# A change to a kernel

A Trainium2 kernel in raw Bass. Each change is traced through the code before it is run; then its result is given, and at the end why.

## The inputs

From the reference program:

~~~python
D_MODEL = 1024
BATCH = 1
SEQ = 128
DEPTH = 2
DEC_BATCH = 1
DEC_SEQ = 256
PAST_LEN = 128
GRID_W = 64
N_ATTN_LAYERS = (DEPTH + 1) // 2
N_HYENA_LAYERS = DEPTH // 2
MLA_HEADS = 8
Q_RANK = 384
KV_RANK = 128
NOPE_DIM = 64
ROPE_DIM = 32
V_DIM = 64
QK_DIM = NOPE_DIM + ROPE_DIM
ROPE_THETA = 10000.0
NA_HEADS = 8
NA_HEAD_DIM = 64
NA_KH = 8
NA_KW = 16
NA_KBW = 2 * NA_KW
NA_WIDTH = NA_HEADS * NA_HEAD_DIM
ATTN_IN = Q_RANK + KV_RANK + ROPE_DIM + 3 * NA_WIDTH
ATTN_OUT = MLA_HEADS * V_DIM + NA_WIDTH
Q_BLOCK = 128
HY_ORDER = 2
HY_BANDS = 8
HY_EMB = 1 + 2 * HY_BANDS
HY_FF = 64
HY_SHORT = 3
HY_TARGET = 1e-2
HY_FAST_DECAY = 0.3
HY_SLOW_DECAY = 1.5
HY_MOD_SHIFT = 0.05
N_GROUPS = 4
EXPERTS_PER_GROUP = 8
N_EXPERTS = N_GROUPS * EXPERTS_PER_GROUP
TOP_K = 2
D_EXPERT = 256
EPS = 1e-6
NEG_INF = -1e30
kernel_name = 'hybrid_mla_natten_hyena_hmoe_step'
~~~

The reference program's inputs, by name, type and shape:

~~~text
x_prompt: float32 [1, 128, 1024]
x_sample: float32 [1, 256, 1024]
cache_mla_ckv: float32 [1, 1, 128, 128]
cache_mla_krope: float32 [1, 1, 128, 32]
cache_na_k: float32 [1, 1, 128, 8, 64]
cache_na_v: float32 [1, 1, 128, 8, 64]
c: float32 [1, 1024]
c_ctx: float32 [1024]
ada_w: float32 [2, 1024, 6144]
ada_b: float32 [2, 6144]
norm_mix: float32 [2, 1024]
norm_ffn: float32 [2, 1024]
attn_w_in: float32 [1, 1024, 2080]
mla_q_norm: float32 [1, 384]
mla_kv_norm: float32 [1, 128]
mla_w_q_up: float32 [1, 384, 768]
mla_w_kv_up: float32 [1, 128, 1024]
mla_q_gain: float32 [1, 96]
mla_k_gain: float32 [1, 96]
na_q_gain: float32 [1, 64]
na_k_gain: float32 [1, 64]
na_rpb: float32 [1, 8, 15, 31]
attn_w_out: float32 [1, 1024, 1024]
hy_w_in: float32 [1, 1024, 3072]
hy_b_in: float32 [1, 3072]
hy_conv_w: float32 [1, 3, 3072]
hy_conv_b: float32 [1, 3072]
hy_filt_w1: float32 [1, 17, 64]
hy_filt_b1: float32 [1, 64]
hy_filt_freq: float32 [1, 2, 64]
hy_filt_w2: float32 [1, 64, 64]
hy_filt_b2: float32 [1, 64]
hy_filt_w3: float32 [1, 64, 4096]
hy_skip: float32 [1, 2, 1024]
hy_w_out: float32 [1, 1024, 1024]
moe_w_group: float32 [2, 1024, 4]
moe_b_group: float32 [2, 4]
moe_w_router: float32 [2, 1024, 32]
moe_b_router: float32 [2, 32]
moe_w_gate: float32 [2, 32, 1024, 256]
moe_w_up: float32 [2, 32, 1024, 256]
moe_w_down: float32 [2, 32, 256, 1024]
~~~

## The kernel

This version passes the check below. Parts that the changes do not touch are left out, as marked.

~~~python
import math
from contextlib import ExitStack
import numpy as np
import concourse.bass as bass
from concourse import mybir
F32 = mybir.dt.float32
I32 = mybir.dt.int32
ALU = mybir.AluOpType
ACT = mybir.ActivationFunctionType
AX = mybir.AxisListType.X
P = 128
D = 1024
KC = D // P
SEQ, DEC = 128, 256
T = (SEQ + DEC) // P
NTOK = T * P
PAST = 128
NH = 8
QR, KVR, NOPE, ROPE, VD = 384, 128, 64, 32, 64
QK = NOPE + ROPE
NAD = 64
NAW = NH * NAD
WIN0 = QR + KVR + ROPE
GRID_W, ROWS = 64, DEC // 64
# ... lines 25 to 27 left out
NG, EPG = 4, 8
NE = NG * EPG
# ... lines 30 to 36 left out
MSLOT = 4608
ESLOT = 6144
RING = 0
RW = RING + 3 * MSLOT
# ... lines 41 to 43 left out
MODO = HTO + T * D
WORK = MODO + 6 * D
# ... lines 46 to 50 left out
MROWO = CTO + 256
# ... lines 52 to 104 left out
class Signal:
    def __init__(self, sem):
        self.sem, self.count = sem, 0
    def by(self, ins, i):
        assert i == self.count, (i, self.count)
        self.count += 1
        ins.then_inc(self.sem, 1)
    def at(self, eng, i):
        eng.wait_ge(self.sem, i + 1)
# ... lines 114 to 116 left out
    def by(self, ins, i):
        self.whole.by(ins, i * self.step + self.offset)
    def at(self, eng, i):
        self.whole.at(eng, i * self.step + self.offset)
class Chain:
    def __init__(self, eng, sem):
        self.eng, self.sem, self.n = eng, sem, 0
    def __call__(self, ins):
        self.n += 1
        ins.then_inc(self.sem, 1)
        self.eng.wait_ge(self.sem, self.n)
def build(nc, a, stage=99):
    ctx = ExitStack()
    with ctx:
        sb = ctx.enter_context(nc.sbuf_tensor("arena", [P, TOTAL], F32))
        ps = ctx.enter_context(nc.psum_tensor("banks", [P, 8, 512], F32))
        mod_d = nc.dram_tensor("mod_rows", (2, 2, 6 * D), F32).ap()
        names = {}
        def sig(name):
            if name not in names:
                names[name] = Signal(ctx.enter_context(nc.semaphore(name)))
            return names[name]
# ... lines 139 to 147 left out
        def sem(name):
            return ctx.enter_context(nc.semaphore(name))
        def v(off, *dims):
            n = int(np.prod(dims))
            ap = sb[:, off:off + n]
            if len(dims) == 2:
                return ap.rearrange("p (a b) -> p a b", a=dims[0])
            if len(dims) == 3:
                return ap.rearrange("p (a b c) -> p a b c", a=dims[0], b=dims[1])
            if len(dims) == 4:
                return ap.rearrange("p (a b c d) -> p a b c d", a=dims[0], b=dims[1], c=dims[2])
            return ap
        def bc(ap, n, at=1):
# ... lines 161 to 171 left out
        ident, upper, ones = tab[:, 0:128], tab[:, 128:256], tab[:, 256:384]
# ... lines 173 to 177 left out
        mrow = v(MROWO, 6, P)
# ... lines 179 to 183 left out
        negmax, rsum = st[:, 88:96], st[:, 96:104]
# ... lines 185 to 191 left out
        def item(n, *dims):
            return v(RING + (n % 3) * MSLOT, *dims)
        def expert(s):
            o = RING + s * ESLOT
            gu = v(o, 2, KC, DE)
            return gu, v(o + 2 * KC * DE, 2, D)
        QT, KT = v(WORK, NH, NTOK), v(WORK + 3072, NH, NTOK + PAST)
        NQT, NKT = v(WORK + 7168, 4, NTOK), v(WORK + 8704, 4, NTOK + PAST)
        V = v(MODO, 4, D)
        bias = v(RW, 2, NH, ROWS, GRID_W)
# ... lines 202 to 209 stand in the diff
        qg, kg = v(RW + 10368, QK), v(RW + 10464, QK)
        lat = v(HO, 3, WIN0)
        cin = v(HO + 3 * WIN0, KVR + ROPE)
        sq = v(HO + 1792, 768)
        rt = v(HO + 2560, 2, NH, 32)
        OT = hT
        gain = v(WORK + 10176, D)
        junk = v(WORK + D, D)
        items0 = ([("ada", 0, n) for n in range(4)] + [("win", i) for i in range(4)] + [("up",)]
                  + [("ada", 0, n) for n in range(4, 12)] + [("ada", 1, n) for n in range(12)]
                  + [("out", 0), ("out", 1)])
        items1 = [("hyin", i) for i in range(6)] + [("w3",), ("hyout", 0), ("hyout", 1)]
        items = items0 + items1
        number = {k: n for n, k in enumerate(items)}
        ndma = {"ada": 2, "up": 2, "w3": 3}
        loads = [0, 0, 0]
        landed = {}
        for n, k in enumerate(items):
# ... lines 228 to 233 left out
        down_free = [sem(f"down_free{i}") for i in range(4)]
# ... lines 235 to 244 left out
        place, owner, turn = {}, [None] * 8, [0]
        def open_(pe, kind, i, freed_by, bank=None):
            b = turn[0] % 8 if bank is None else bank
            turn[0] += 1
            for name, j in owner[b] or ():
                sig(name).at(pe, j)
            owner[b] = freed_by
            place[kind, i] = b
            return ps[:, b, :]
        def close(mm, kind, i):
            sig("psum_" + kind).by(mm, i)
        def read(eng, kind, i):
            sig("psum_" + kind).at(eng, i)
            return ps[:, place[kind, i], :]
        units = ([("nq", t) for t in range(3)] + [("nk", t) for t in range(3)]
# ... lines 260 to 262 left out
        for kind, t in units[:6] + [("nv", t) for t in range(3)] + units[6:]:
# ... lines 264 to 266 left out
        n = 0
        for kind, t in units + [("ck", 3)]:
            for j in range(2 if kind in "qk" else 1):
                uT[kind, t, j] = n
# ... lines 271 to 280 stand in the diff
        def router_off():
            return WORK + 6400
        def steps_of(eng, e):
            return (eng.value_load(tbi[0:1, bass.ds(e, 1)], min_val=1, max_val=MAXPER),
                    eng.value_load(tbi[0:1, bass.ds(e + NE, 1)], min_val=0, max_val=MAXSTEPS))
# ... lines 286 to 339 left out
        def _(pe):
            def mm(out, lhsT, rhs, start=True, stop=True):
                return pe.matmul(out, lhsT, rhs, start=start, stop=stop, skip_group_check=True)
            def arrived(k):
                pe.wait_ge(item_loaded[number[k] % 3], landed[k])
                return number[k]
            def used(ins, k):
                sig("item_used").by(ins, number[k])
            def ada(l, n, bank=None):
                i = arrived(("ada", l, n))
                w = item(i, KC, 512)
                brow = v(RING + (i % 3) * MSLOT + 4096, 512)
                o = open_(pe, "ada", l * 12 + n, [("ada_row", l * 12 + n)], bank)
                for k in range(KC):
                    for g in range(4):
                        mm(o[32 * g:32 * g + 32, 0:P], cT[:, k, :], w[:, k, g * P:(g + 1) * P], k == 0, False)
                for g in range(4):
                    last = mm(o[32 * g:32 * g + 32, 0:P], ones[0:1, 0:32], brow[0:1, g * P:(g + 1) * P], False, True)
                close(last, "ada", l * 12 + n)
# ... lines 359 to 365 stand in the diff
                    name, i = evicted(u, t, j)
                    sig(name).at(pe, i)
            def scaled_transposes(u):
                for t in range(T):
                    sig("xdiag").at(pe, u // 2 * 3 + t)
                    for j in range(2):
                        i = (u * 3 + t) * 2 + j
                        o = open_(pe, "hT", i, [evicted(u, t, j)], 2 + t * 2 + j if u == 0 else None)
                        for k in range(4):
                            c = slice((4 * j + k) * P, (4 * j + k + 1) * P)
                            last = mm(o[:, k * P:(k + 1) * P], x[:, t, c], xdiag[:, t, :])
                        close(last, "hT", i)
            def transposes(u, tiles=range(T)):
                for t in tiles:
                    sig("h").at(pe, u // 2 * 3 + t)
                    for j in range(2):
                        i = (u * 3 + t) * 2 + j
                        o = open_(pe, "hT", i, [evicted(u, t, j)])
                        for k in range(4):
                            last = pe.transpose(o[:, k * P:(k + 1) * P], h[:, t, 4 * j + k, :], ident)
# ... lines 386 to 396 left out
            def attention():
# ... lines 398 to 429 left out
                def turn_unit(kind, t):
# ... lines 431 to 437 left out
                    for j in range(2 if kind in "qk" else 1):
                        i = uT[kind, t, j]
                        o = open_(pe, "uT", i, [("uT", i)])
                        for b in range(4):
                            if kind in "qk":
                                hd = 4 * j + b
# ... lines 444 to 447 left out
                def turn_latents(t):
                    o = open_(pe, "latT", t, [("latT", t)])
                    if t < T:
                        sig("lat").at(pe, t)
                        for c in range(4):
                            last = pe.transpose(o[:, c * P:(c + 1) * P], lat[:, t, c * P:(c + 1) * P], ident)
                    else:
                        last = pe.transpose(o[:, 3 * P:4 * P], cin[:, 0:KVR], ident)
                    close(last, "latT", t)
                produce("nq", 0)
                for n, (kind, t) in enumerate(units):
                    if n + 1 < len(units):
                        if units[n + 1] == ("q", 0):
# ... lines 461 to 465 left out
                        produce(*units[n + 1])
                    if n in at_unit:
                        ada(*at_unit[n])
# ... lines 469 to 515 stand in the diff
                pe.wait_ge(route_loaded, 80 * (l + 1))
                for t in range(T):
                    transposes(u, (t,))
                    hT_ready(u, t)
                    for k in range(KC):
                        last = mm(o_logit[:, t * 36:(t + 1) * 36], hT[:, k, t * P:(t + 1) * P], WR[:, k, :], k == 0, k == KC - 1)
                close(last, "logit", l)
                sig("choice").at(pe, l)
                both = v(WORK + 6832 + 480, T, NE)
                o = open_(pe, "rank", l, [("pos", l)])
                for t in range(T):
                    for s in range(t + 1):
                        last = mm(o[:, t * NE:(t + 1) * NE], upper if s == t else ones, both[:, s, :], s == 0, s == t)
                close(last, "rank", l)
                o = open_(pe, "count", l, [("count", l)])
                for t in range(T):
                    last = mm(o[0:NE, 0:P], both[:, t, :], ones, t == 0, t == T - 1)
                close(last, "count", l)
# ... lines 534 to 607 left out
                def four_experts(r, first):
                    n, b = steps_of(pe, r * 4)
                    for s in range(4):
                        pe.wait_ge(gu_loaded[s], (r + 1) * 32 + l * 32 * (NE // 4))
# ... lines 612 to 623 left out
                        pe.wait_ge(down_loaded[s], (r + 1) * 16 + l * 16 * (NE // 4))
# ... lines 625 to 784 left out
            o = open_(pe, "gains", 0, [("gains", 0)], 0)
            close(pe.transpose(o[:, 0:16], gain_rows[0:16, :], ident[0:16, 0:16]), "gains", 0)
            ada(0, 0, 1)
            scaled_transposes(0)
            for n in range(1, 4):
                ada(0, n, (n + 1) % 2)
                turn_row(0, n - 1)
# ... lines 792 to 798 stand in the diff
                moe(0)
            if stage >= 3:
# ... lines 801 to 806 left out
        @block.vector
        def _(dve):
            link = Chain(dve, sem("dve_chain"))
            def tt(o, p, q, op):
                return dve.tensor_tensor(o, p, q, op)
            def ada_row(m):
                o = read(dve, "ada", m)
                if m >= 6:
                    l, n = (m - 6) // 12, (m - 6) % 12
                    if n < 4:
                        sig("psum_colT").at(dve, l * 4 + n)
                    else:
                        dve.wait_ge(mod_stored[0 if n < 6 else 1 if n < 10 else 2], 64 * (l + 1))
                sig("ada_row").by(dve.tensor_copy(mrow[:, m % 6, :], o[:, 0:P]), m)
            def scales(u):
                dve.wait_ge(gain_loaded, 16 * (u // 2 + 1))
                dve.wait_ge(sb_loaded, 32 * (u // 2 + 1))
                for g in range(2):
                    link(dve.scalar_tensor_tensor(mod[:, g, 1, :], mod[:, g, 1, :], 1.0, gain, ALU.add, ALU.mult))
            def norm(u, t):
                sig("rstd").at(dve, u * 3 + t)
                g = min(t, 1)
                ht = h[:, t].rearrange("p k q -> p (k q)")
# ... lines 830 to 836 stand in the diff
                else:
                    ins = dve.scalar_tensor_tensor(slope[:, k, :], o, 1.0, bc(gains[:, l, k], 2, 2), ALU.add, ALU.mult)
                sig("colT").by(ins, l * 4 + n)
            def scaled(u, t):
                sig("rstd").at(dve, u * 3 + t)
                sig("xdiag").by(dve.tensor_scalar(xdiag[:, t, :], ident, rstd[:, t:t + 1], None, ALU.mult), u // 2 * 3 + t)
            def modulated(u, t):
                sig("colT").at(dve, u // 2 * 4 + 3)
                o = read(dve, "hT", (u * 3 + t) * 2 + 1)
                g = min(t, 1)
                for k in range(4, KC):
                    ins = dve.tensor_scalar(hT[:, k, t * P:(t + 1) * P], o[:, (k - 4) * P:(k - 3) * P], slope[:, k, g:g + 1],
                                            shift[:, k, g:g + 1], ALU.mult, ALU.add)
                sig("hTd").by(ins, u // 2 * 3 + t)
            def residual(l):
                dve.wait_ge(gate_loaded, 32 * (2 * l + 1))
                for j in range(2):
                    for t in range(T):
# ... lines 855 to 858 left out
                        sig("xmix").by(tt(x[:, t, c], x[:, t, c], tmp[:, i % 2, :], ALU.add), i)
# ... lines 860 to 862 left out
            def attention():
# ... lines 864 to 869 left out
                    sig("lat").by(dve.tensor_copy(lat[:, t, QR + KVR:WIN0], kv[:, KVR:KVR + ROPE]), t)
                for n, (kind, t) in enumerate(units):
                    if n - 1 in at_unit:
                        l, c = at_unit[n - 1]
                        ada_row(l * 12 + c)
                    b = n % 2
                    sig("sq").at(dve, n)
                    w = NOPE if kind != "q" else QK
                    red = dve.tensor_reduce(hms[:, b, :], sq[:, 0:NH * w].rearrange("p (h w) -> p h w", h=NH), AX, ALU.add)
                    if kind == "k":
                        link(red)
                        red = dve.tensor_scalar(hms[:, b, :], hms[:, b, :], lat_ms[:, t, 2:3], None, ALU.add)
                    sig("hms").by(red, n)
                    sig("hrs").at(dve, n)
                    if n >= 2:
                        pk, pt = units[n - 2]
# ... lines 886 to 889 left out
                    if kind in ("nq", "nk"):
                        o = read(dve, "proj", proj[kind, t, 0])
                        dv = d[:, 0:NAW].rearrange("p (h w) -> p h w", h=NH)
                        link(tt(dv, o.rearrange("p (h w) -> p h w", h=NH), bc(hrs[:, b, :], NAD, 2), ALU.mult))
                        sig("normed").by(tt(dv, dv, bc(nqg if kind == "nq" else nkg, NH, 1), ALU.mult), n)
                        continue
                    dv = d.rearrange("p (h w) -> p h w", h=NH)
                    if kind == "k":
                        sig("vout").at(dve, t)
                    for j in range(2):
                        o = read(dve, "proj", proj[kind, t, j])
                        hs = slice(4 * j, 4 * j + 4)
                        if kind == "q":
                            ins = tt(dv[:, hs, :], o[:, 0:384].rearrange("p (h w) -> p h w", h=4), bc(hrs[:, b, hs], QK, 2), ALU.mult)
                        else:
                            ins = tt(dv[:, hs, 0:NOPE], o.rearrange("p (h w) -> p h w", h=4)[:, :, 0:NOPE], bc(hrs[:, b, hs], NOPE, 2), ALU.mult)
                    if kind == "k":
                        kr = lat[:, t, QR + KVR:WIN0] if t < T else cin[:, KVR:KVR + ROPE]
                        ins = tt(dv[:, :, NOPE:QK], bc(kr, NH, 1), bc(hrs[:, b, :], ROPE, 2), ALU.mult)
                    link(ins)
                    ins = tt(dv, dv, bc(qg if kind == "q" else kg, NH, 1), ALU.mult)
                    if t in (1, 2):
                        link(ins)
                        r = dv[:, :, NOPE:QK]
                        o = 480 + (t - 1) * 64
                        cos, sin = tab[:, o:o + 32], tab[:, o + 32:o + 64]
                        tt(rt[:, 0], r, bc(cos, NH, 1), ALU.mult)
                        for half in range(2):
# ... lines 918 to 920 left out
                            ins = tt(dst, src, bc(sn, NH, 1), ALU.mult)
# ... lines 922 to 952 stand in the diff
                dve.wait_ge(route_loaded, 80 * (l + 1))
                ov = o[:, 0:108].rearrange("p (t c) -> p t c", t=T)
                ins = tt(logit, ov, bc(brt, T, 1), ALU.add)
# ... lines 956 to 963 left out
                big = [v(WORK + 6832 + 48 + 96 * i, T, NE) for i in range(4)]
                EL, oh1, oh2, kb = big
                link(dve.reduce_max(gm, G, AX))
# ... lines 967 to 970 left out
                link(dve.reduce_max(km, key, AX))
# ... lines 972 to 1044 left out
                with dve.Fori(0, NE) as e:
                    n, b = steps_of(dve, e)
                    with dve.Fori(0, n) as j:
# ... lines 1048 to 1051 left out
                        dve.tensor_scalar(e1, ex, 1.0, None, ALU.add).then_inc(s_["moe_dve"], 1)
                        dve.wait_ge(s_["moe_dve"], g * 4 + 2)
                        dve.reciprocal(e2, e1).then_inc(s_["moe_dve"], 1)
# ... lines 1055 to 1059 left out
                        tt(share, parts[:, 0, :], parts[:, 1, :], ALU.add).then_inc(s_["moe_share"], 1)
# ... lines 1061 to 1213 left out
            sig("cexp").at(dve, 0)
            link(dve.tensor_scalar(ce, ce, 1.0, None, ALU.add))
            link(dve.reciprocal(ce, ce))
            sig("cT").by(tt(cT[:, :, 0:2].rearrange("p k r -> p r k"), cv_, ce, ALU.mult), 0)
            sig("gains").by(dve.tensor_copy(gains.rearrange("p l k -> p (l k)"), read(dve, "gains", 0)[:, 0:16]), 0)
            ada_row(0)
            for t in range(T):
                scaled(0, t)
            sig("gains").at(dve, 0)
            for n in range(1, 4):
                ada_row(n)
                columns(0, n - 1)
            columns(0, 3)
            for t in range(T):
                modulated(0, t)
            if stage >= 1:
# ... lines 1230 to 1242 left out
        def _(act):
# ... lines 1244 to 1258 left out
            def hT_out(u):
                if u % 2 == 0:
                    sig("colT").at(act, u // 2 * 4 + 3)
                for t in range(T):
                    if u % 2 == 0:
                        o = read(act, "hT", (u * 3 + t) * 2)
                        g = min(t, 1)
                        for k in range(4):
                            ins = act.activation(hT[:, k, t * P:(t + 1) * P], o[:, k * P:(k + 1) * P], ACT.Identity,
                                                 bias=shift[:, k, g:g + 1], scale=slope[:, k, g:g + 1])
# ... lines 1269 to 1274 left out
            def attention():
                for t in range(T):
# ... lines 1277 to 1281 left out
                    sig("lat_ms").by(act.activation(sq[:, 512:512 + ROPE], kv[:, KVR:KVR + ROPE], ACT.Square, scale=QK ** -0.5,
                                                    accum_out=lat_ms[:, t, 2:3]), t)
# ... lines 1284 to 1308 left out
                def turned(kind, t):
                    for j in range(2 if kind in "qk" else 1):
# ... lines 1311 to 1315 left out
                        else:
                            dst = (NQT if kind == "nq" else NKT)[:, :, ts_]
                        sig("uT").by(act.activation(dst, o, ACT.Copy), i)
                square_unit(0)
                for n, (kind, t) in enumerate(units):
                    if n + 1 < len(units):
                        if units[n + 1] == ("q", 0):
                            for tt_ in range(T):
                                o = read(act, "proj", proj["nv", tt_, 0])
                                sig("nv").by(act.activation(V[:, tt_, NAW:], o, ACT.Copy), tt_)
                            for tt_ in range(4):
                                o = read(act, "latT", tt_).rearrange("p (c t) -> p c t", c=4)
                                c0 = 0 if tt_ < T else 3
                                sig("latT").by(act.activation(LT[:, c0:4, tt_ * P:(tt_ + 1) * P], o[:, c0:4, :], ACT.Copy), tt_)
# ... lines 1330 to 1333 left out
                turned("ck", 3)
                sig("lat").at(act, 0)
# ... lines 1336 to 1365 stand in the diff
                act.activation(sc[:, 24:36], sc[:, 24:36], ACT.Exp)
                sig("choice").at(act, l)
                sig("gexp").by(act.activation(sc[:, 20:23], sc[:, 20:23], ACT.Exp), l)
                for k in range(KC):
                    o = read(act, "xs", (l * KC + k) * 2)
                    sig("xs_a").by(act.activation(XS[:, k, 0:512], o, ACT.Copy), l * KC + k)
                for r in range(2):
                    sig("wr").by(act.activation(wr[:, r, :], read(act, "rows", l * 4 + 2 + r)[:, 0:NTOK], ACT.Copy), l * 2 + r)
                pg, pt = (ps[:, place[n, l], :] for n in ("pg", "pt"))
# ... lines 1375 to 1379 left out
                def rows_out(g, last_of):
                    act.wait_ge(s_["moe_py"], g)
                    if last_of is not None:
                        act.sem_inc(down_free[last_of], 1)
                    act.wait_ge(s_["moe_move"], g + 1)
                    act.activation(ysb, py, ACT.Copy).then_inc(s_["moe_y"], 1)
                def gates(g):
                    act.wait_ge(s_["moe_pg"], g + 2)
                    act.activation(gsb.rearrange("p i q f -> p (i q f)"), pg, ACT.Copy).then_inc(s_["moe_g"], 1)
                def sigmoid(g):
                    act.wait_ge(s_["moe_pt"], g + 1)
                    act.activation(ex, pt[:, 0:2 * M].rearrange("p (f m) -> p f m", f=2), ACT.Exp, scale=-1.0).then_inc(s_["moe_e"], 1)
# ... lines 1392 to 1412 left out
                act.activation(ex, ex, ACT.Copy).then_inc(sig("moe_end").sem, 1)
# ... lines 1414 to 1509 left out
        def _(pool):
# ... lines 1511 to 1541 left out
            def hyena():
                for b in range(4):
# ... lines 1544 to 1547 left out
                    if b == 0:
                        pool.wait_ge(item_loaded[number[("w3",)] % 3], landed[("w3",)])
# ... lines 1550 to 1560 left out
            if stage >= 1:
                pool.dma_start(V[:, 3, NAW:], a["cache_na_v"].rearrange("b a t h d -> (b a t) (h d)")).then_inc(in_ctxv, 16)
                sig("psum_hT").at(pool, 5)
                for dst, nme in ((cin[:, 0:KVR], "cache_mla_ckv"), (cin[:, KVR:], "cache_mla_krope")):
                    pool.dma_start(dst, a[nme].rearrange("b a t c -> (b a t) c")).then_inc(in_ctx, 16)
                pool.dma_start(cnk, a["cache_na_k"].rearrange("b a t h d -> (b a t) (h d)")).then_inc(in_ctx, 16)
# ... lines 1567 to 1575 stand in the diff
                    link(pool.affine_select(out=b[:, :, 0:48], in_=b[:, :, 0:48], compare_op=ALU.is_ge, fill=NEG,
                                            base=8, pattern=[[0, 64], [1, 48]], channel_multiplier=-1))
# ... lines 1578 to 1583 stand in the diff
            if stage >= 3:
                rms(2)
# ... lines 1586 to 1590 left out
        def _(sp):
            def load(k):
                n = number[k]
# ... lines 1594 to 1596 left out
                if k[0] == "ada":
                    _, l, c = k
                    sp.dma_start(item(n, KC, 512), a["ada_w"][l].rearrange("(p k) n -> p k n", k=KC)[:, :, c * 512:(c + 1) * 512]).then_inc(s, 16)
                    o = RING + (n % 3) * MSLOT + 4096
                    sp.dma_start(sb[0:1, o:o + 512], a["ada_b"][l:l + 1, c * 512:(c + 1) * 512]).then_inc(s, 16)
                elif k[0] == "win":
                    c0, w = (0, WIN0) if k[1] == 0 else (WIN0 + NAW * (k[1] - 1), NAW)
                    sp.dma_start(item(n, KC, w), a["attn_w_in"][0].rearrange("(p k) n -> p k n", k=KC)[:, :, c0:c0 + w]).then_inc(s, 16)
                elif k[0] == "up":
                    sp.dma_start(item(n, 3, NH * QK), a["mla_w_q_up"][0].rearrange("(c p) n -> p c n", p=P)).then_inc(s, 16)
                    sp.dma_start(v(RING + (n % 3) * MSLOT + 2304, NH * 2 * NOPE), a["mla_w_kv_up"][0]).then_inc(s, 16)
# ... lines 1608 to 1612 left out
                elif k[0] == "w3":
                    for dr in range(2):
                        sp.dma_start(W3[dr * FF:(dr + 1) * FF, :], a["hy_filt_w3"][0, :, dr * 2 * D:(dr + 1) * 2 * D]).then_inc(s, 16)
                    sp.dma_start(skip_row[0:1, :], a["hy_skip"].rearrange("o r d -> o (r d)")).then_inc(s, 16)
            def wait_used(eng, k):
                if k[0] == "ada":
                    sig("psum_ada").at(eng, k[1] * 12 + k[2])
                elif k == ("win", 0):
                    sig("psum_kvr").at(eng, T - 1)
                elif k[0] == "win":
                    sig("psum_proj").at(eng, proj[("nq", "nk", "nv")[k[1] - 1], T - 1, 0])
                elif k[0] == "up":
                    sig("psum_proj").at(eng, proj["k", 3, 1])
                elif k[0] in ("out", "hyout"):
                    sig("psum_out").at(eng, (6 if k[0] == "hyout" else 0) + k[1] * 3 + 2)
                elif k[0] == "hyin":
                    sig("psum_hp").at(eng, k[1] * 4 + 3)
                elif k[0] == "w3":
                    sig("skip").at(eng, 7)
            def store_mod(l, j):
                c0, n = ((4, 2), (6, 4), (10, 2))[j]
                m0 = l * 12 + c0
                sig("ada_row").at(sp, m0 + n - 1)
                dst = mod_d[l].rearrange("r (c g x) -> g r c x", c=12, g=4)
                for g in range(4):
                    sp.dma_start(dst[g, :, c0:c0 + n, :], mrow[32 * g:32 * g + 2, m0 % 6:m0 % 6 + n, :]).then_inc(mod_stored[j], 16)
            def load_mod(l):
# ... lines 1640 to 1647 left out
            def load_experts(l):
                def one(s, e, uses):
# ... lines 1650 to 1655 left out
                    if uses is not None:
                        sp.wait_ge(down_free[s], uses)
# ... lines 1658 to 1664 left out
            def load_router(l):
# ... lines 1666 to 1668 left out
                sp.dma_start(brt[:, NG:36], rows(a["moe_b_router"], l * NE, NE)).then_inc(route_loaded, 16)
# ... lines 1670 to 1673 left out
            if stage >= 1:
# ... lines 1675 to 1678 left out
                sp.dma_start(bias.rearrange("p a b c d -> p (a b c d)"), a["bias"]).then_inc(in_bias, 16)
                groups = {(l, n): (l, j) for l in range(2) for j, n in enumerate((5, 9, 11))}
                for k in items0[9:]:
                    load(k)
                    n = number[k] - 2
                    if items[n][0] == "ada" and items[n][1:] in groups:
                        store_mod(*groups[items[n][1:]])
# ... lines 1686 to 1692 stand in the diff
                sig("xmix").at(sp, 5)
                load_experts(0)
                load_gate(0, 1)
            if stage >= 3:
# ... lines 1697 to 1699 left out
                for half in range(2):
                    sp.dma_start(w2[0:FF, half * FF:(half + 1) * FF], a["hy_filt_w2"][0]).then_inc(in_hy, 16)
# ... lines 1702 to 1709 stand in the diff
                    sp.dma_start(hrow[24 * c:24 * c + 24, :], a[nme].rearrange("o (c p) -> (o c) p", p=P)).then_inc(in_rows, 16)
                for tap in range(3):
# ... lines 1712 to 1718 left out
                for k in items1[3:6]:
                    load(k)
                load(items1[6])
                load(items1[7])
                load(items1[8])
# ... lines 1724 to 1758 left out
    arrays.update(in_tab=table(), in_dft=dft_table(), in_zt=zt, in_win=win)
# ... lines 1760 to 1764 left out
~~~

## The check

Each version is built for the chip and then run in the instruction-level simulator with its race detector on. The run must end, and the outputs must be finite and agree with the reference within bounds. A version can fail by a data race, a semaphore race, a deadlock, NaN or inf, wrong values, a read of memory that it has not written, or a refusal by the build. The simulator fills memory that was never written with NaN and refuses most reads of bytes that still belong to an earlier tile.

## Change 1, to the kernel above

~~~diff
--- before.py
+++ after.py
@@ -202,8 +202,8 @@
         LT = v(RW + 4096, 4, NTOK + PAST)
         NB = v(RW + 6144, 2, NH * QK)
         cnk = v(RW + 7680, NAW)
-        PB = v(RW + 8192, 2, 3, P)
-        PTS = v(RW + 8960, 2, 3, P)
+        PB = [v(RW + 8192, 2, 3, P), v(RW + 6144, 2, 3, P)]
+        PTS = [v(RW + 8960, 2, 3, P), v(RW + 6912, 2, 3, P)]
         tmp = v(RW + 8192, 2, 512)
         qn, kvn = v(RW + 9728, QR), v(RW + 10112, KVR)
         nqg, nkg = v(RW + 10240, NAD), v(RW + 10304, NAD)
@@ -271,10 +271,10 @@
                 n += 1
         chunks = [(0, n) for n in range(4, 12)] + [(1, n) for n in range(12)]
         at_unit = {7: chunks[0], 9: chunks[1]}
-        at_head = {int(2.6 * n) + 1: c for n, c in enumerate(chunks[2:])}
+        at_pair = {int(1.32 * n) + 1: c for n, c in enumerate(chunks[2:])}
         sub0 = [(1, n) for n in range(4)]
-        heads = [(kind, t, hd) for kind in range(2) for t in range(T) for hd in range(NH)]
-        NU = len(heads)
+        pairs = [(kind, t, hd) for kind in range(2) for t in range(T) for hd in range(0, NH, 2)]
+        NU = len(pairs)
         MLA_SCALE = QK ** -0.5
         def nkeys(t):
             return 1 if t == 0 else 3
@@ -359,7 +359,12 @@
             def turn_row(l, n):
                 sig("ada_row").at(pe, l * 12 + n)
                 i = l * 4 + n
-                o = open_(pe, "colT", i, [("colT", i)], i % 2 if l == 0 else None)
+                if l == 0:
+                    o = open_(pe, "colT", i, [("colT", i)], i % 2)
+                else:
+                    place["colT", i] = 7
+                    sig("colT").at(pe, i - 1)
+                    o = ps[:, 7, P:2 * P]
                 close(pe.transpose(o[:, 0:P], mrow[:, (l * 12 + n) % 6, :], ident), "colT", i)
             def hT_ready(u, t):
                 for j in range(2):
@@ -469,47 +474,49 @@
                     turn_unit(kind, t)
                 turn_unit("ck", 3)
                 def scores(i):
-                    kind, t, hd = heads[i]
+                    kind, t, hd = pairs[i]
                     if i == 0:
                         sig("uT").at(pe, uT["ck", 3, 0])
                         pe.wait_ge(in_ctxv, 16)
-                    o = open_(pe, "S", i, [("expd", i)])
                     k0, k1 = (0, P) if t == 0 else (P, NTOK + PAST)
-                    if kind == 0:
-                        q, k = QT[0:QK, hd, t * P:(t + 1) * P], KT[0:QK, hd, k0:k1]
-                    else:
-                        r = 64 * (hd % 2)
-                        q, k = NQT[r:r + 64, hd // 2, t * P:(t + 1) * P], NKT[r:r + 64, hd // 2, k0:k1]
-                    close(mm(o[:, 0:k1 - k0], q, k), "S", i)
+                    for r in range(2):
+                        o = open_(pe, "S", 2 * i + r, [("expd", i)], 2 * (i % 2) + r)
+                        if kind == 0:
+                            q, k = QT[0:QK, hd + r, t * P:(t + 1) * P], KT[0:QK, hd + r, k0:k1]
+                        else:
+                            q, k = (m[64 * r:64 * r + 64, hd // 2] for m in (NQT, NKT))
+                            q, k = q[:, t * P:(t + 1) * P], k[:, k0:k1]
+                        last = mm(o[:, 0:k1 - k0], q, k)
+                    sig("psum_S").by(last, i)
                 def turn_probs(i):
-                    o = open_(pe, "PT", i, [("PT", i)])
                     sig("prob").at(pe, i)
-                    for b in range(nkeys(heads[i][1])):
-                        last = pe.transpose(o[:, b * P:(b + 1) * P], PB[:, i % 2, b, :], ident)
-                    close(last, "PT", i)
+                    for r in range(2):
+                        o = open_(pe, "PT", 2 * i + r, [("PT", i)], 4 + r)
+                        for b in range(nkeys(pairs[i][1])):
+                            last = pe.transpose(o[:, b * P:(b + 1) * P], PB[i % 2][:, r, b, :], ident)
+                    sig("psum_PT").by(last, i)
                 def values(i):
-                    kind, t, hd = heads[i]
-                    if hd % 2 == 0:
-                        open_(pe, "O", i // 2, [("OT", i // 2)])
-                    o = ps[:, place["O", i // 2], :]
+                    kind, t, hd = pairs[i]
+                    o = open_(pe, "O", i, [("OT", i)], 6)
                     sig("PT").at(pe, i)
                     n = nkeys(t)
-                    r = 64 * (hd % 2)
                     for b in range(n):
-                        last = mm(o[r:r + 64, 0:P], V[:, 0 if t == 0 else 1 + b, kind * 512 + hd * 64:kind * 512 + hd * 64 + 64],
-                                  PTS[:, i % 2, b, :], b == 0, b == n - 1)
+                        for r in range(2):
+                            last = mm(o[64 * r:64 * r + 64, 0:P],
+                                      V[:, 0 if t == 0 else 1 + b, kind * 512 + (hd + r) * 64:kind * 512 + (hd + r) * 64 + 64],
+                                      PTS[i % 2][:, r, b, :], b == 0, b == n - 1)
                     sig("pv").by(last, i)
-                for i in range(NU + 2):
+                for i in range(NU + 3):
                     if i < NU:
                         scores(i)
-                    if 1 <= i <= NU:
-                        turn_probs(i - 1)
-                    if i >= 2:
-                        values(i - 2)
-                    if i in at_head:
-                        ada(*at_head[i])
-                    if i - 1 in at_head and at_head[i - 1] in sub0:
-                        turn_row(*at_head[i - 1])
+                    if 2 <= i <= NU + 1:
+                        turn_probs(i - 2)
+                    if i >= 3:
+                        values(i - 3)
+                    if i in at_pair:
+                        ada(*at_pair[i], 7)
+                    if i - 1 in at_pair and at_pair[i - 1] in sub0:
+                        turn_row(*at_pair[i - 1])
             def moe(l):
                 u = 2 * l + 1
                 o_logit = open_(pe, "logit", l, [("logit", l)])
@@ -792,7 +799,7 @@
             turn_row(0, 3)
             if stage >= 1:
                 attention()
-                sig("OT").at(pe, NU // 2 - 1)
+                sig("OT").at(pe, NU - 1)
                 for i in range(6):
                     out_part(0, "out", i, 0, KC)
             if stage >= 2:
@@ -830,7 +837,7 @@
                 link(dve.scalar_tensor_tensor(ht, x[:, t, :], rstd[:, t:t + 1], mod[:, g, 1, :], ALU.mult, ALU.mult))
                 sig("h").by(tt(ht, ht, mod[:, g, 0, :], ALU.add), u // 2 * 3 + t)
             def columns(l, n):
-                o = read(dve, "colT", l * 4 + n)[:, 0:P].rearrange("p (g r) -> p g r", g=4)[:, :, 0:2]
+                o = read(dve, "colT", l * 4 + n)[:, l * P:(l + 1) * P].rearrange("p (g r) -> p g r", g=4)[:, :, 0:2]
                 k = slice(n % 2 * 4, n % 2 * 4 + 4)
                 if n < 2:
                     ins = dve.tensor_copy(shift[:, k, :], o)
@@ -922,31 +929,34 @@
                         link(ins)
                         ins = tt(r, rt[:, 0], rt[:, 1], ALU.add)
                     sig("normed").by(ins, n)
-                for i in range(NU + 2):
-                    if 1 <= i <= NU:
-                        j = i - 1
-                        n = nkeys(heads[j][1])
-                        sig("expd").at(dve, j)
-                        c = rsum[:, j % 8:j % 8 + 1]
-                        link(dve.reciprocal(c, c))
-                        pb = PB[:, j % 2, 0:n, :]
-                        sig("prob").by(dve.tensor_scalar(pb, pb, c, None, ALU.mult), j)
+                for i in range(NU + 1):
                     if i < NU:
-                        kind, t, hd = heads[i]
+                        kind, t, hd = pairs[i]
                         n = P if t == 0 else 3 * P
-                        o = read(dve, "S", i)
+                        sig("psum_S").at(dve, i)
+                        o = ps[:, 2 * (i % 2):2 * (i % 2) + 2, :]
                         if kind == 1 and t > 0:
                             if hd == 0:
                                 sig("bias").at(dve, 1)
-                            link(tt(o[:, 0:DEC], o[:, 0:DEC], bias[:, t - 1, hd].rearrange("p r c -> p (r c)"), ALU.add))
-                        c = negmax[:, i % 8:i % 8 + 1]
-                        link(dve.reduce_max(c, o[:, 0:n], AX))
+                            link(tt(o[:, :, 0:DEC], o[:, :, 0:DEC], bias[:, t - 1, hd:hd + 2].rearrange("p h r c -> p h (r c)"), ALU.add))
+                        c = negmax[:, 2 * (i % 4):2 * (i % 4) + 2]
+                        link(dve.reduce_max(c, o[:, :, 0:n], AX))
                         sig("negmax").by(dve.tensor_scalar(c, c, -(MLA_SCALE if kind == 0 else 1.0), None, ALU.mult), i)
-                    if i in at_head:
-                        l, n = at_head[i]
+                    if i >= 1:
+                        j = i - 1
+                        n = nkeys(pairs[j][1])
+                        sig("expd").at(dve, j)
+                        c = rsum[:, 2 * (j % 4):2 * (j % 4) + 2]
+                        link(dve.reciprocal(c, c))
+                        for r in range(2):
+                            pb = PB[j % 2][:, r, 0:n, :]
+                            ins = dve.tensor_scalar(pb, pb, c[:, r:r + 1], None, ALU.mult)
+                        sig("prob").by(ins, j)
+                    if i in at_pair:
+                        l, n = at_pair[i]
                         ada_row(l * 12 + n)
-                    if i - 1 in at_head and at_head[i - 1] in sub0:
-                        columns(*at_head[i - 1])
+                    if i - 1 in at_pair and at_pair[i - 1] in sub0:
+                        columns(*at_pair[i - 1])
             def moe(l):
                 both = v(WORK + 6832 + 480, T, NE)
                 o = read(dve, "logit", l)
@@ -1336,30 +1346,31 @@
                 store(a["new_mla_ckv"].rearrange("b a t c -> (b a t) c"), lat[:, 0, QR:QR + KVR])
                 store(a["new_mla_krope"].rearrange("b a t c -> (b a t) c"), lat[:, 0, QR + KVR:WIN0])
                 store(a["new_na_v"].rearrange("b a t h d -> (b a t) (h d)"), V[:, 0, NAW:])
-                for i in range(NU + 2):
-                    if 1 <= i <= NU:
-                        j = i - 1
-                        n = nkeys(heads[j][1])
-                        o = read(act, "PT", j)
-                        if j >= 2:
-                            sig("pv").at(act, j - 2)
-                        sig("PT").by(act.activation(PTS[:, j % 2, 0:n, :], o[:, 0:n * P].rearrange("p (b k) -> p b k", b=n), ACT.Copy), j)
+                for i in range(NU + 3):
                     if i < NU:
-                        kind, t, hd = heads[i]
+                        kind, t, hd = pairs[i]
                         n = nkeys(t)
                         sig("negmax").at(act, i)
                         if i >= 2:
                             sig("psum_PT").at(act, i - 2)
-                        o = read(act, "S", i)
-                        sig("expd").by(act.activation(PB[:, i % 2, 0:n, :].rearrange("p b k -> p (b k)"), o[:, 0:n * P], ACT.Exp,
-                                                      bias=negmax[:, i % 8:i % 8 + 1], scale=MLA_SCALE if kind == 0 else 1.0,
-                                                      accum_out=rsum[:, i % 8:i % 8 + 1]), i)
-                    if i >= 2 and i % 2 == 1:
+                        for r in range(2):
+                            c = 2 * (i % 4) + r
+                            ins = act.activation(PB[i % 2][:, r, 0:n, :].rearrange("p b k -> p (b k)"), ps[:, 2 * (i % 2) + r, 0:n * P], ACT.Exp,
+                                                 bias=negmax[:, c:c + 1], scale=MLA_SCALE if kind == 0 else 1.0, accum_out=rsum[:, c:c + 1])
+                        sig("expd").by(ins, i)
+                    if 2 <= i <= NU + 1:
                         j = i - 2
-                        kind, t, hd = heads[j]
+                        n = nkeys(pairs[j][1])
+                        sig("psum_PT").at(act, j)
+                        if j >= 2:
+                            sig("pv").at(act, j - 2)
+                        o = ps[:, 4:6, 0:n * P].rearrange("p r (b k) -> p r b k", b=n)
+                        sig("PT").by(act.activation(PTS[j % 2][:, :, 0:n, :], o, ACT.Copy), j)
+                    if i >= 3:
+                        j = i - 3
+                        kind, t, hd = pairs[j]
                         sig("pv").at(act, j)
-                        sig("OT").by(act.activation(OT[:, kind * 4 + hd // 2, t * P:(t + 1) * P],
-                                                    ps[:, place["O", j // 2], 0:P], ACT.Copy), j // 2)
+                        sig("OT").by(act.activation(OT[:, kind * 4 + hd // 2, t * P:(t + 1) * P], ps[:, 6, 0:P], ACT.Copy), j)
             def moe(l):
                 sc = v(WORK + 6832, 48)
                 sig("gx").at(act, l)
@@ -1567,9 +1578,11 @@
                 for t in range(T):
                     sig("lat_ms").at(pool, t)
                     power(lat_rs[:, t, 0:2], lat_ms[:, t, 0:2], 2, "lat_rs", t)
-                for n in range(len(units)):
+                def unit_power(n):
                     sig("hms").at(pool, n)
                     power(hrs[:, n % 2, :], hms[:, n % 2, :], 8, "hrs", n)
+                for n in range(6):
+                    unit_power(n)
                 pool.wait_ge(in_bias, 16)
                 for hf in range(2):
                     b = bias[64 * hf:64 * hf + 64].rearrange("p a b c d -> p (a b c) d")
@@ -1578,6 +1591,8 @@
                     sig("bias").by(pool.affine_select(out=b[:, :, 16:64], in_=b[:, :, 16:64], compare_op=ALU.is_ge, fill=NEG,
                                                       base=-9, pattern=[[0, 64], [-1, 48]], channel_multiplier=1), hf)
                     sig("bias").at(pool, hf)
+                for n in range(6, len(units)):
+                    unit_power(n)
             if stage >= 2:
                 rms(1)
                 moe(0)
@@ -1686,7 +1701,7 @@
                         if items[n][1:] == (0, 5):
                             load_gate(0, 0)
             if stage >= 2:
-                sig("OT").at(sp, NU // 2 - 1)
+                sig("OT").at(sp, NU - 1)
                 sp.wait_ge(out_sem, 64)
                 load_mod(0)
                 load_router(0)
@@ -1702,8 +1717,10 @@
                 for i, src in enumerate((a["hy_filt_b1"][0], a["hy_filt_freq"][0, 0], a["hy_filt_b2"][0], a["hy_filt_freq"][0, 1])):
                     for half in range(1 if i < 2 else 2):
                         sp.dma_start(fcol[half * FF:(half + 1) * FF, i:i + 1], src.rearrange("(p o) -> p o", o=1)).then_inc(in_hy, 16)
-                for i, k in enumerate(items1[:3]):
-                    sp.wait_ge(down_free[i], NE // 4)
+                for k in items1[:3]:
+                    o = number[k] % 3 * MSLOT
+                    for s in range(o // ESLOT, (o + MSLOT - 1) // ESLOT + 1):
+                        sp.wait_ge(down_free[s], NE // 4)
                     load(k)
                 sp.wait_ge(down_free[3], NE // 4)
                 for c, (nme, n) in enumerate((("hy_b_in", 24), ("hy_conv_b", 24))):
~~~

### Trace

1. The hunks, in order.
- `PB`, `PTS` become lists of two 768-word buffers; the second ones sit at `RW + 6144` and `RW + 6912`, over `NB`.
- `at_pair`, `pairs`: `NU` goes from 48 to 24.
- `turn_row`, layer 1: transposes into `ps[:, 7, P:2 * P]` without `open_`, after `colT` i-1.
- PE loop: S in banks 0-3, PT in 4-5, O in 6, `ada` in 7; lags 2 and 3.
- PE `OT` wait at `NU - 1`.
- `columns` reads columns `l * P:(l + 1) * P`.
- DVE loop: two banks per instruction, `negmax` and `rsum` in pairs.
- ACT loop: two Exp per pair, one PT copy, one OT copy.
- Pool, two hunks: the `bias` masking moves between units 5 and 6.
- SP `OT` wait at `NU - 1`.
- SP `down_free` waits computed from slot overlap.

2. Aliasing of `PB[1]` and `PTS[1]`. `NB` spans 6144 to 7680; `PB[1]` is 6144 to 6912, `PTS[1]` 6912 to 7680, and `cnk` starts at 7680. Can Exp of pair 1 overwrite `NB` while PE still transposes from it? `scores(0)` holds `sig("uT").at(pe, uT["ck", 3, 0])`, the eviction of the last unit transposed. Exp 1 follows `negmax` 1, `psum_S` 1 and so that wait. Any DMA reader of `NB` is in lines left out. `PB[1]` is written by Exp before DVE and PE read it, over `0:n` in all three places.

3. Schedule of `at_pair`. Keys for n = 0..17: 1, 2, 3, 4, 6, 7, 8, 10, 11, 12, 14, 15, 16, 18, 19, 20, 22, 23. All are distinct and below 25, the DVE trip count. Chunk (1,0) runs at trip 8, (1,1) at 10, (1,2) at 11, (1,3) at 12, so `turn_row` and `columns` run at trips 9, 11, 12, 13.

4. Progress. PE trip i needs `expd` i-2 (ACT trip i-2), `PT` i-3 and `OT` i-4 (ACT trip i-1) and `prob` i-2 (DVE trip i-1). ACT trip i needs `negmax` i, `psum_PT` i-2 and `pv` i-3, all from trip i of DVE or PE. `negmax` i needs only `psum_S` i, which opens PE's trip, and the rest of DVE trip i-1. DVE's `prob` i-1 needs `expd` i-1. `turn_row(1,1)` at trip 11 needs `ada_row` 13 (DVE trip 10) and `colT` 4 (DVE trip 9). The last trips 24, 25, 26 give `PT` 22, 23 and `OT` 21, 22, 23; both `OT` waits at index 23 are met. No cycle appears among the printed lines.

5. Banks 0 to 6 and buffer reuse. Explicit banks still go through `open_`, which waits on the earlier owner. Trip 2 reopens banks 0-1 after `expd` 0; DVE's accesses there precede `negmax` 0. `PB[i % 2]` is rewritten after `psum_PT` i-2, `PTS[j % 2]` after `pv` j-2. Columns `2 * (i % 4)` reach 7, inside the 8 of `negmax` and `rsum`. `negmax` i is written after DVE met `expd` i-2; `rsum` i is written after `psum_PT` i-2, later than `prob` i-4. One signal on the second instruction of a pair rests on the Trainium skill, "PSUM — Partial Sum Buffer": matmuls complete in program order, and the ScalarE and VectorE queues are strict FIFO. The page promises completion order for matmuls only, so the ACT and DVE pairs remain a smaller doubt.

6. Accumulation in bank 6. The two groups interleave, each with `b == 0` as start, on partitions 0-63 and 64-127. These are different quadrants, so neither start clears the other's bits. The two NA score matmuls use row halves 0 and 64 and write different banks.

7. Operands. `ps[:, 0:2, :]` steps 512 words inside one row of the 8 x 512 tensor. `tt` has one PSUM input and an fp32 PSUM output. `reduce_max` maps `[P, 2, n]` to `[P, 2]`. The PT copy has three free dimensions on both sides, `(2, n, 128)`. Each is a legal engine and memory pairing.

8. Bank 7, trips 9 and 10. PE trip 9 transposes into columns 128-255 after `ada_row` 12 and `colT` 3. DVE trip 9 runs `negmax` 9, `prob` 8, then `columns(1, 0)`, which reads those columns on all 128 partitions. PE trip 10 calls `ada(1, 1, 7)`, writing columns 0-127 on all four quadrants. Does anything place it after `colT` 4? `owner[7]` is still `[("ada_row", 12)]`, because the new branch sets `place` only. The other waits of PE trip 10 are `expd` 8, `PT` 7, `prob` 8, `OT` 6 and the item load. `prob` 8 is issued before `columns(1, 0)`. `expd` 8, `PT` 7 and `OT` 6 come from ACT trips 8 and 9, which depend on DVE up to `negmax` 9 only. The load depends on `psum_ada` and on SP's `ada_row` waits, none later than 12 here. The PE write and the DVE read of bank 7 are unordered.

9. Bank 7, trip 11. PE closes `ada(1, 2)` with `psum_ada` 14 and goes straight to `turn_row(1, 1)`, whose waits `ada_row` 13 and `colT` 4 are already met. `psum_ada` 14 also releases DVE's `ada_row(14)`, the copy of `o[:, 0:P]`. The transpose into columns 128-255 and that copy are released at the same point with no wait between them. Trip 12 repeats both patterns: `ada(1, 3)` waits on `ada_row` 14 only, against `columns(1, 1)`, and `turn_row(1, 2)` runs against `ada_row(15)`. The same page of the Trainium skill states that two engines on one bank and quadrant collide even at disjoint columns, and that guarding must be by bank. Before the change `open_` gave `colT` its own bank and owner. The bytes are disjoint and each `ada` group is complete before the transpose clears bits, so the arithmetic is unaffected; the fault is the conflict.

10. `columns` indices. For l = 0 it reads 0:128, for l = 1 128:256 of bank 7, written by `turn_row`; `colT` i-1 guards the rewrite of those columns.

11. Pool. `in_bias` is now awaited before `hrs` 6. SP's waits before the bias load are left out. The ring loads up to `("up",)` depend on `kvr` and `nq` projections, which need no unit past 5. The order of `hrs` indices stays 0, 1, 2 and onward.

12. SP. `items0` has 31 entries, so numbers 31, 32, 33 use slots 1, 2, 0. Slot 1 (4608-9215) waits on experts 0 and 1, slot 2 (9216-13823) on 1 and 2, slot 0 on 0. Each load waits on every expert slot it overlaps.

13. Weighing. The pipeline advances, values and shapes hold, and nothing printed offends the build. The missing order on bank 7 holds on every schedule, first between `columns(1, 0)` and `ada(1, 1)`, then at trips 11 and 12. A pass needs a detector that compares bytes only. The forecast is a data race reported as a PSUM bank conflict in bank 7.

Verdict before the run: it fails with a data race (chance of passing: 33 in 100).

### Result

The version failed with a data race.

~~~text
PsumBankConflict: PSUM bank conflict (core 0): PE WRITE(banks) and the earlier DVE READ(banks) both use PSUM bank 7, partitions 0-31, and nothing orders them: the earlier instruction is DVE instruction #165 and engine PE is only synchronized with DVE instructions through #164.
Prior Instruction I-5428 : DVE TensorCopy wait:S[psum_colT]>=5 out=[dt.float32@arena_set+53040:[[53184, 128], [1, 8]]] in=[dt.float32@banks_set+3712:[[4096, 128], [32, 4], [1, 2]]]  update:S[colT]++1
Current Instruction I-1104 :  PE Matmult wait:S[ada_row]>=13 out=[dt.float32@banks_set+3584:[[4096, 32], [1, 128]]] in=[dt.float32@arena_set:[[53184, 128], [1, 128]], dt.float32@arena_set+51900:[[53184, 128], [1, 32]]] start_tensor_calc=True stop_tensor_calc=False tile_size=(128, 32) tile_position=(0, 0) 
~~~

## Trying a fix

Step 8 found this fault. I-5428, `psum_colT` >= 5 at offset 3712, is `columns(1, 0)`; I-1104, `ada_row` >= 13 at 3584, opens `ada(1, 1, 7)`. Bank 7's `owner` needs handing both ways, which also closes step 9's clashes at trips 11 and 12.

~~~diff
--- before.py
+++ after.py
@@ -363,6 +363,8 @@
                     o = open_(pe, "colT", i, [("colT", i)], i % 2)
                 else:
+                    for name, j in owner[7]:
+                        sig(name).at(pe, j)
+                    owner[7] = [("colT", i)]
                     place["colT", i] = 7
-                    sig("colT").at(pe, i - 1)
                     o = ps[:, 7, P:2 * P]
                 close(pe.transpose(o[:, 0:P], mrow[:, (l * 12 + n) % 6, :], ident), "colT", i)
~~~

`turn_row` now waits for the newest `ada_row`, and the next `ada` waits for `colT`, so PE and DVE alternate on bank 7. No cycle appears: DVE also runs `ada_row` before `columns` in a trip. At trip 13 the owner is `colT` 6, so its column rewrite stays guarded. `turn` is untouched and later banks do not move. The main risk is a fault after trip 10 that the stop hid. Chance of passing: 86 in 100.

The patched version passed the check.

The run confirms that one owner record for bank 7 clears the conflict and hides no second fault in the simulator; the patched version was not run on a chip. The patch cures the fault and keeps the spare columns and the pair schedule. It gives up the overlap of `ada` with `columns`, and of `turn_row` with `ada_row`, in that bank. The pass covers the change as a whole, and proves no hunk alone.

## Why change 1 failed

The rule that decides the case is in the message and in the Trainium skill, "PSUM — Partial Sum Buffer": two engines on one bank and quadrant must be ordered, whatever the columns. By that page an overlap on a chip raises `PSUM_COLLISION` and mostly corrupts the read (not run).

Before the change, `open_(pe, "colT", i, [("colT", i)], ...)` recorded an owner, so any later opener of the bank waited on `colT`.

The trace in hindsight. Step 8 decided it, and the message bears it out. Step 4 is false at "`negmax` i needs only `psum_S` i": pairs 16 and 20 also hold `sig("bias").at(dve, 1)`. The message settles step 13's doubt: the detector compares banks, not only bytes. Step 9's pairs follow from the code but were not reported, since the report stops at the first conflict. The trace leaves out one more of step 8's kind: `ada(1, 4)` at trip 14 waits on `ada_row` 15 and `prob` 12, neither later than `columns(1, 3)`; the patched version makes it wait on `colT` 7. Step 8's load waits, step 11's ring loads and step 2's readers of `NB` rested on left-out lines.

To carry over. When a change puts a second result into spare columns of a PSUM bank outside the helper that records the bank's owner, list every PE, DVE and ACT access of that bank, reads and writes alike, and find a chain of semaphore waits that orders each cross-engine pair that shares a quadrant; disjoint columns do not excuse it.
